# A change to a kernel

A Trainium2 kernel in raw Bass. Each change is traced through the code before it is run; then its result is given, and at the end why.

## The inputs

From the reference program:

~~~python
D_MODEL = 1024
BATCH = 1
SEQ = 256
DEPTH = 1
CTX_LEN = 256
GRID_W = 64
HEAD_DIM = 64
GQA_HEADS = 8
GQA_KV_HEADS = 2
GQA_GROUP = GQA_HEADS // GQA_KV_HEADS
DIFF_HEADS = 4
DIFF_V_DIM = 2 * HEAD_DIM
MIX_WIDTH = GQA_HEADS * HEAD_DIM + DIFF_HEADS * DIFF_V_DIM
A_Q_COLS = GQA_HEADS * HEAD_DIM
A_KV_COLS = GQA_KV_HEADS * HEAD_DIM
B_QK_COLS = DIFF_HEADS * 2 * HEAD_DIM
B_V_COLS = DIFF_HEADS * DIFF_V_DIM
QKV_COLS = A_Q_COLS + 2 * A_KV_COLS + 2 * B_QK_COLS + B_V_COLS
Q_BLOCK = 128
ROPE_THETA = 10000.0
N_EXPERTS = 32
TOP_K = 4
D_FF = D_MODEL
SWIGLU_ALPHA = 1.702
SWIGLU_LIMIT = 7.0
EXPERT_BLOCK = 128
N_MOD = 6
EPS = 1e-6
DEPTH_2 = 2
N_MIXERS = 2
N_RET = (DEPTH_2 + 1) // 2
N_S5 = DEPTH_2 // 2
RET_HEADS = 4
RET_DK = D_MODEL // RET_HEADS
RET_DV = 2 * RET_DK
RET_QK = RET_HEADS * RET_DK
RET_V = RET_HEADS * RET_DV
RET_PROJ = 2 * RET_QK + 2 * RET_V
RET_CHUNK = 128
ROPE_BASE = 10000.0
S5_GROUP = 16
S5_GROUPS = D_MODEL // S5_GROUP
S5_STATE = 64
def setup_inputs(seed=0):
    out = dict(first_inputs(seed))
    for name, value in second_inputs(seed + 1).items():
        if name != "x":
            out[name + "_2"] = value
    return out
def setup_inputs(seed=0):
    import zlib
    import numpy as np
    out = dict(_drawn_inputs(seed))
    spreads = {}
    factors = {'g_attn': 3.538,
     'gqa_q_norm': 8.0,
     'gqa_k_norm': 8.0,
     'b_router': 3.978,
     'b_in': 8.0,
     'b_out': 8.0,
     's5_lam_re_2': 64.0,
     's5_log_dt_2': 16.211,
     's5_b_re_2': 25.743,
     's5_b_im_2': 24.979,
     's5_c_re_2': 23.706,
     's5_c_im_2': 28.024,
     'ffn_conv_b_2': 5.172,
     'final_norm_g_2': 7.944,
     'diff_subln': 3.825,
     's5_lam_im_2': 5.839}
    for name, (base, spread) in spreads.items():
        noise = np.random.default_rng([zlib.crc32(name.encode()), seed]).standard_normal(out[name].shape)
        drawn = base * np.exp(spread * noise) if base else spread * noise
        out[name] = __import__('jax').numpy.asarray(drawn.astype(out[name].dtype))
    for name, factor in factors.items():
        out[name] = (out[name] * factor).astype(out[name].dtype)
    return out
~~~

## The kernel

This version passes the check below. Parts that the changes do not touch are left out, as marked.

~~~python
from contextlib import ExitStack
import numpy as np
import concourse.bass as bass
from concourse import mybir
F32 = mybir.dt.float32
I32 = mybir.dt.int32
U32 = mybir.dt.uint32
ALU = mybir.AluOpType
ACT = mybir.ActivationFunctionType
AX_X = mybir.AxisListType.X
P = 128
T = 256
TT = T // P
D = 1024
KD = D // P
HD = 64
EPS = 1e-6
N_KEYS = 512
# ... lines 19 to 23 left out
E = 32
TOP_K = 4
CAP = 64
BLOCKS = T // CAP
PAIRS = E // 2
MAX_JOBS = T * TOP_K // CAP
# ... lines 30 to 41 left out
ROUND = 1.5 * 2.0 ** 23
PI2_A = 6.28125
PI2_B = float(np.float32(np.float32((TWO_PI - PI2_A) * 2 ** 20).round() / 2 ** 20))
PI2_C = float(TWO_PI - PI2_A - PI2_B)
PI_IN = 3.1415925
RING = 6
SLAB = 4096
BANK = 512
ARENA = 17100
SMALL = {}
_at = 0
for _name, _width in (
    ("cond", 16), ("b_ada", 48), ("g_attn", 8), ("g_q", 1), ("g_k", 1), ("g_sub", 1), ("g_ffn", 8),
    ("g_final", 8), ("b_in", E * 16), ("cond2", 8), ("b_ada2", 96), ("lam_re", S5_PAIRS),
    ("lam_im", S5_PAIRS), ("log_dt", S5_PAIRS), ("s5_d", 8), ("conv_w", 2 * 3 * KF),
    ("conv_b", 2 * KF), ("g_final2", 8), ("dlam", 4 * HD), ("b_router", E),
):
    SMALL[_name] = (_at, _width)
    _at += _width
N_SMALL = _at
CONST = {}
_at = 0
for _name, _width in (
    ("ident", P), ("ones", P), ("head_ones", P), ("rope_perm", P), ("rope_cos", T), ("rope_sin", T),
    ("before", P), ("pick", P), ("slots", (BLOCKS + 1) * CAP), ("experts", E), ("inv_freq", 1), ("in_mask", 2),
    ("state_mask", 2), ("eps", 1), ("decay", RET_HEADS * 2 * T),
):
    CONST[_name] = (_at, _width)
    _at += _width
N_CONST = _at
def constants():
    c = np.zeros((P, N_CONST), np.float32)
    def put(name, a):
        at, width = CONST[name]
        c[:, at:at + width] = np.asarray(a, np.float32).reshape(P, width)
    p = np.arange(P)
    put("ident", np.eye(P))
    put("ones", np.ones((P, P)))
    put("head_ones", (p[:, None] // HD) == (p[None, :] // HD))
# ... lines 81 to 84 left out
    put("rope_perm", perm)
    n_freq = HD // 4
    inv = (np.float32(10000.0) ** (-np.arange(n_freq, dtype=np.float32) / n_freq)).astype(np.float32)
    t = np.arange(T)
    place = np.where((p[:, None] % HD) < 32, t[None] // 64, t[None] % 64).astype(np.float32)
    ang = (place * inv[p % 16][:, None]).astype(np.float32).astype(np.float64)
    put("rope_cos", np.cos(ang))
    put("rope_sin", np.sin(ang))
    put("before", p[:, None] < p[None, :])
    put("pick", (p[:, None] % 32 == p[None, :]) & (p[None, :] < 2))
    put("slots", np.broadcast_to(np.arange((BLOCKS + 1) * CAP), (P, (BLOCKS + 1) * CAP)))
    put("experts", np.broadcast_to(np.arange(E), (P, E)))
    half = P
    put("inv_freq", np.float32(10000.0) ** (-np.arange(half, dtype=np.float32) / half))
    put("in_mask", np.stack([(p // GROUP) % 2 == g for g in range(2)], 1))
    put("state_mask", np.stack([p // STATE == g for g in range(2)], 1))
    put("eps", np.full((P, 1), EPS))
    lag = t[None, None, :] - (p[:, None, None] + P * np.arange(2)[None, :, None])
    decay = np.zeros((P, RET_HEADS, 2, T))
    for h in range(RET_HEADS):
        log_gamma = np.log1p(-2.0 ** (-5.0 - h))
        decay[:, h] = np.where(lag >= 0, np.exp(log_gamma * np.maximum(lag, 0)), 0.0) / 16.0
    put("decay", decay)
# ... lines 108 to 123 left out
def plan():
# ... lines 125 to 133 left out
    def modulation(keys, first=None, flush=True):
        for i, key in enumerate(keys):
            slab(key, 1)
            before = keys[i - 1] if i else first
            if before:
                chunk(("cols", before))
# ... lines 140 to 152 left out
    before = None
    for j in range(12):
        n = 2 if j < 8 else 1
        modulation(ada[:n], before, flush=False)
        before = ada[n - 1]
# ... lines 158 to 164 left out
    chunk(("cols", before))
# ... lines 166 to 179 left out
    before = None
    for step in RET_STEPS:
        if step[0] == "ada2":
            modulation([step], before, flush=False)
            before = step
        else:
            chunk(step)
    chunk(("cols", before))
# ... lines 188 to 214 left out
    def mark(self, ins):
        ins.then_inc(self.sem, 1)
        self.n += 1
    def link(self, ins):
        self.mark(ins)
        self.eng.wait_ge(self.sem, self.base + self.n)
def transformer_blocks_kernel(nc, small, const, xT, cT, pos, w_ada, w_qkv, w_o, w_router, w_in,
# ... lines 222 to 224 left out
    with ctx:
        def sb(name, shape, dt=F32):
            return ctx.enter_context(nc.sbuf_tensor(name, shape, dt))
        def sem(name):
            return ctx.enter_context(nc.semaphore(name))
# ... lines 230 to 234 left out
        rstd = sb("rstd", [P, 4, T])
# ... lines 236 to 241 left out
        arena = sb("arena", [P, ARENA])
        psum = ctx.enter_context(nc.psum_tensor("psum", [P, 8, BANK], F32))
        def con(name, *dims):
            at, width = CONST[name]
            return consts[:, at:at + width]
        def sml(name):
            at, width = SMALL[name]
            return smalls[:, at:at + width]
        def flat(ap):
            return ap.rearrange("p a b -> p (a b)")
        class Carve:
            def __init__(self, at=0):
                self.at = at
            def __call__(self, *shape):
                n = int(np.prod(shape))
                a = arena[:, self.at:self.at + n]
                self.at += n
                assert self.at <= ARENA, self.at
                if len(shape) == 2:
                    return a.rearrange("p (a b) -> p a b", b=shape[1])
                if len(shape) == 3:
                    return a.rearrange("p (a b c) -> p a b c", b=shape[1], c=shape[2])
                return a
        cut = Carve()
# ... lines 266 to 269 left out
        rope_t = cut(2, BANK)
# ... lines 271 to 279 left out
        cut = Carve()
        h_moe = cut(KD, T)
        h_tok = cut(TT, D)
        y_moe = cut(KD, T)
        x_e = cut(KD, P)
        h_cat = cut(4, BANK)
# ... lines 286 to 288 left out
        y_slot = cut(D)
        g_slot = cut(T)
        sel = cut(TT, P)
        gsel = cut(TT, P)
        bias = cut(2, 16)
        flags = cut(BLOCKS - 1, E)
        cum = cut((BLOCKS - 1) * E)
        jobs_f = cut(MAX_JOBS + 3)
        jobs = cut(MAX_JOBS + 3).bitcast(I32)
        w_rt = cut(KD, E)
        b_out_sb = cut(D)
        logits = cut(TT, E)
        top = cut(TT, 8)
# ... lines 302 to 308 stand in the diff
        gates_t = cut(T)
        count = tiny[:, 400:432]
        gate_sum = tiny[:, 434:438]
        cut = Carve()
        h2 = cut(KD, T)
        after_h2 = cut.at
        rq = cut(8, T)
        rk = cut(8, T)
        rv = cut(TT, 2048)
# ... lines 318 to 324 left out
        after_decay = con("decay")
        cut = Carve(after_h2)
        val = cut(KF, T)
        after_val = cut.at
        conv = after_decay[:, 0:4 * T].rearrange("p (a b) -> p a b", b=2 * T)
        conv_t = after_decay[:, 4 * T:8 * T].rearrange("p (a b) -> p a b", b=2 * T)
        cut = Carve(after_val)
        cos_t = cut(S5_PAIRS, P)
        sin_t = cut(S5_PAIRS, P)
        tab_t = cut(BANK)
        tab_u = cut(BANK)
        cut = Carve(after_h2)
        u5 = cut(KD, T)
        gl = cut(KD, T)
        z_place = cut(3, BANK)
        assert cut.at <= after_val
        y5 = h2
        z1 = z_place[:, 0, :]
        z2 = flat(rstd[:]).rearrange("p (a b) -> p a b", b=BANK)
# ... lines 344 to 347 left out
        at = CONST["rope_perm"][0]
        assert CONST["inv_freq"][0] - at >= S5_PAIRS * 32
        c_neg = consts[:, at:at + S5_PAIRS * 32].rearrange("p (a b) -> p a b", b=32)
# ... lines 351 to 375 left out
        h_ready = sem("h_ready")
# ... lines 377 to 394 left out
        mask_ready = sem("mask_ready")
# ... lines 396 to 432 left out
        class ExpertSems:
            def __init__(self, tag, halves, base):
                self.halves, self.base = halves, base
                self.product_ready = sem(f"product_ready{tag}")
                self.h_copied = sem(f"h_copied{tag}")
# ... lines 438 to 440 left out
                self.gates_copied = sem(f"gates_copied{tag}")
                self.y_copied = sem(f"y_copied{tag}")
# ... lines 443 to 455 left out
        def source(key):
            kind, s = (key, 0) if isinstance(key, str) else (key[0], key[-1])
            if kind == "ada":
                return cols(w_ada, BANK * s, BANK * s + BANK)
            if kind == "ada2":
                return cols(w_ada2[key[1]], BANK * s, BANK * s + BANK)
            if kind in QKV_COLS:
                return cols(w_qkv, *QKV_COLS[kind])
            if kind in ("wo0", "wo1"):
                n = int(kind[2])
                return cols(w_o, BANK * n, BANK * n + BANK)
# ... lines 467 to 500 left out
        MAPS = []
# ... lines 502 to 527 left out
        H_BASE = {0: 0, 1: 8, 2: 16, 4: 24, 5: 32, 6: 40, 7: 48}
# ... lines 529 to 593 left out
        def _(pe):
# ... lines 595 to 606 left out
            def features(key, rhs, per_chunk, k_tiles=KD, m_tiles=4, first=None):
                arrived(key)
                w = slab(key)
                for m in range(m_tiles):
# ... lines 611 to 613 left out
                    width = BANK // per_chunk
                    for k in range(k_tiles):
# ... lines 616 to 618 left out
                        n, at = r.shape[-1], (m % per_chunk) * width
# ... lines 620 to 638 left out
            def h_tiles(i):
                return lambda k: pe.wait_ge(h_ready, H_BASE[i] + k + 1)
# ... lines 641 to 649 left out
            def modulation_cols(key):
                begin(("cols", key))
                copied(pe, (key, 0))
                for m in range(4):
                    ins = nc.tensor.matmul(bank(("cols", key))[:, m * P:m * P + P],
                                           rows_of(key)[:, m * P:m * P + P], con("pick"),
                                           start=True, stop=True)
                end(ins)
            def modulation(keys, cond, before=None, flush=True):
                for key in keys:
                    modulation_rows(key, cond(key))
                    if before:
                        modulation_cols(before)
                    before = key
                if flush:
                    modulation_cols(before)
                return before
# ... lines 667 to 672 left out
            pe.wait_ge(h_ready, 8)
# ... lines 674 to 690 left out
            for i in range(3):
                begin(("qknorm", i))
                pe.wait_ge(qk_square, 1 if i < 2 else 2)
                end(nc.tensor.matmul(bank(("qknorm", i)), con("head_ones"), flat(sq[:, 2 * i:2 * i + 2, :]),
# ... lines 695 to 697 left out
            for t in range(KEY_TILES):
# ... lines 699 to 703 left out
                for i in ROPES_AFTER[t]:
# ... lines 705 to 712 left out
                    end(nc.tensor.matmul(bank(("rope", i))[:, 0:src.shape[-1]], con("rope_perm"), src,
# ... lines 714 to 718 left out
            def scores(u):
# ... lines 720 to 723 left out
                tile, part, kt, b = MAPS[u]
                nc.tensor.matmul(psum[:, 4 + u % 2, :], q_all[part:part + HD, tile, b * P:b * P + P],
                                 k_all[part:part + HD, kt, :], start=True, stop=True
                                 ).then_inc(scores_ready, 1)
            def turn(n, maps):
# ... lines 729 to 731 left out
                for kt in range(KEY_TILES):
                    for u in maps:
                        ins = nc.tensor.matmul(psum[:, 6 + n % 2, kt * P:kt * P + P],
# ... lines 735 to 738 left out
            before = None
            scores(0)
            scores(1)
            for j in range(12):
                u0, n0 = (2 * j, 2 * j) if j < 8 else (16 + 4 * (j - 8), 16 + 2 * (j - 8))
                if j < 8:
# ... lines 745 to 749 left out
                    before = modulation(ada[:2], conds, before, flush=False)
# ... lines 751 to 761 left out
                else:
# ... lines 763 to 767 left out
                    before = modulation(ada[:1], conds, before, flush=False)
# ... lines 769 to 777 left out
            modulation_cols(before)
# ... lines 779 to 793 left out
            for i in range(2):
                pe.wait_ge(qk_square, 3 + i)
                nc.tensor.matmul(psum[:, 4 + i, :], con("ones"), flat(sq[:, 2 * i:2 * i + 2, :]),
# ... lines 797 to 800 left out
            pe.wait_ge(mix_ready, 1)
            for n in range(2):
                for m in (0, 2):
                    wo_tile(n, m, 4, KD)
                    wo_tile(n, m + 1, 0, KD)
# ... lines 806 to 814 stand in the diff
            end(ins)
            for c in range(4):
                begin(("htok", c))
                for m in range(4):
                    k = 4 * (c % 2) + m
                    ins = nc.tensor.matmul(bank(("htok", c))[:, m * P:m * P + P],
                                           h_moe[:, k, (c // 2) * P:(c // 2) * P + P], con("ident"),
# ... lines 822 to 824 left out
            pe.wait_ge(mask_ready, 1)
            b = bank(("pos", 0))
            nc.tensor.matmul(b[:, 0:E], con("before"), mask[:, 0, :], start=True, stop=True)
            nc.tensor.matmul(b[:, E:2 * E], con("ones"), mask[:, 0, :], start=True, stop=False)
            nc.tensor.matmul(b[:, E:2 * E], con("before"), mask[:, 1, :], start=False, stop=True)
# ... lines 830 to 835 stand in the diff
            end(ins)
            for c in range(4):
                begin(("bout", c))
                if c == 0:
                    pe.wait_ge(bout_in, 16)
                    copied(pe, ("gates", 0))
                for m in range(2):
                    k = 2 * c + m
                    ins = nc.tensor.matmul(half(("bout", c), m), b_out_sb[0:E, k * P:k * P + P],
                                           gates_t[0:E, :], start=True, stop=True)
# ... lines 846 to 848 left out
            def gather(s, n):
                width = CAP * s.halves
                pe.wait_ge(s.sel_ready, n)
                for c in range(2):
                    for m in range(4):
                        k = 4 * c + m
                        for t in range(TT):
                            ins = nc.tensor.matmul(psum[:, c, m * P:m * P + width],
                                                   h_tok[:, t, k * P:k * P + P], sel[:, t, 0:width],
# ... lines 858 to 870 stand in the diff
                width = CAP * s.halves
                def product(p, act):
                    for e in range(s.halves):
                        full(s.halves * p + e)
# ... lines 875 to 891 stand in the diff
                product(1, x_e)
                turn_h(0)
                product(2, x_e)
                turn_h(1)
                product(3, x_e)
                turn_h(2)
                turn_h(3)
                gather(s, i + 2)
# ... lines 900 to 906 stand in the diff
                product(4, lin)
                pe.wait_ge(s.gates_copied, i + 1)
                product(5, lin)
            def last_scatter(s, n):
                pe.wait_ge(s.y_copied, n * 2 + 2)
                scatter(s, 0, n * 4 + 1)
            gather(moe, 1)
            with pe.Fori(0, PAIRS) as i:
# ... lines 915 to 917 left out
                experts(moe, i, full, lambda j: (SLABS_1 + j) % RING)
# ... lines 919 to 921 left out
            with pe.If(n_jobs > 0):
                gather(again, 1)
                with pe.Fori(0, n_jobs) as i:
                    experts(again, i, lambda j: pe.wait_ge(again_full[j], i * 16 + 16), lambda j: j)
# ... lines 926 to 933 left out
            for s in range(4):
                arrived(("rv", s))
                tokens(("rv", s), lambda k, t: h2[:, k, t * P:t * P + P], TT, BANK)
# ... lines 937 to 939 left out
            before = None
            for step in RET_STEPS:
                kind, h = step[0], step[1]
                if kind == "ada2":
                    before = modulation([step], conds, before, flush=False)
                    continue
                begin(step)
                if kind == "rs":
                    for m in range(TT):
# ... lines 949 to 951 left out
                elif kind == "ro":
                    c = step[2]
                    if c == 0:
                        pe.wait_ge(ret_s, h + 1)
                        if h == 0:
                            for s in range(4):
                                for t in range(TT):
                                    copied(pe, (("rv", s), t))
                    for m in range(2):
                        for t in range(TT):
                            at = h * 512 + (2 * c + m) * P
                            ins = nc.tensor.matmul(half(step, m), rv[:, t, at:at + P],
                                                   rs[:, t * T:t * T + T], start=(t == 0), stop=(t == 1))
                elif kind == "rmean":
                    copied(pe, ("ro", h, 0))
                    copied(pe, ("ro", h, 1))
                    for k in range(4):
                        ins = nc.tensor.matmul(half(step, 0), con("ones"), ro[:, k, :],
                                               start=(k == 0), stop=(k == 3))
                else:
                    pe.wait_ge(ret_sq, h + 1)
                    for k in range(4):
                        ins = nc.tensor.matmul(half(step, 0), con("ones"), sq[:, k, :],
                                               start=(k == 0), stop=(k == 3))
                end(ins)
            modulation_cols(before)
# ... lines 978 to 1005 left out
            for u in range(S5_PAIRS):
# ... lines 1007 to 1015 left out
                for n, (mat, z) in enumerate(terms):
                    ins = nc.tensor.matmul(psum[32 * q:32 * q + 32, 4 + j % 2, 0:T], mat, z,
# ... lines 1018 to 1025 left out
        def _(act):
            own = Steps(act, act_step)
            def norm(i):
# ... lines 1029 to 1046 left out
                nc.scalar.activation(tiny[:, 538:539], con("eps"), ACT.Ln)
            def guesses(pairs, n, signal):
                for out, src in pairs:
                    own.mark(nc.scalar.activation(out, src, ACT.Ln, scale=1.0 / n, bias=con("eps")))
# ... lines 1051 to 1053 left out
            def guess(key, out, width, n, signal):
                read_ready(act, key)
                guesses([(out, bank(key)[:, 0:width])], n, signal)
            def apply(i):
                guess(("norm", i), rstd[:, 0, :], T, D, guess_ready)
                scale_and_shift(i)
            def scale_and_shift(i):
# ... lines 1061 to 1069 left out
                for k in range(KD):
                    act.wait_ge(normed_ready, 4 * i + k // 2 + 1)
                    nc.scalar.activation(out[:, k, :], out[:, k, :], ACT.Identity,
                                         scale=aff[:, row, k:k + 1], bias=shift[:, k:k + 1]
                                         ).then_inc(h_ready, 1)
# ... lines 1075 to 1087 left out
            guess(("norm", 0), rstd[:, 0, :], T, D, guess_ready)
            norm(1)
            act.wait_ge(normed_ready, 4)
            guess(("norm", 1), rstd[:, 0, :], T, D, guess_ready)
# ... lines 1092 to 1097 left out
            def copy(key, out, width=BANK, scale=1.0):
                read_ready(act, key)
                src = bank(key)[:, 0:width]
                if len(out.shape) == 3:
                    src = src.rearrange("p (a b) -> p a b", b=out.shape[2])
# ... lines 1103 to 1117 left out
            for i in range(4):
                copy(("vb", i), v_all[:, i, P:P + BANK])
            def probabilities(u):
# ... lines 1121 to 1123 left out
                nc.scalar.activation(probs[:, u % 4, :], psum[:, 4 + u % 2, :], ACT.Exp,
                                     bias=soft[:, u, 0:1], scale=ATT_SCALE, accum_out=soft[:, u, 1:2]
                                     ).then_inc(probs_ready, 1)
            def copy_turned(n):
# ... lines 1128 to 1141 left out
                dst = p_t[:, slot, :].rearrange("p (k t) -> p k t", t=T)[:, :, b * P:b * P + P]
                src = psum[:, 6 + n % 2, :].rearrange("p (k t) -> p k t", t=P)
                nc.scalar.activation(dst, src, ACT.Copy).then_inc(pt_ready, 1)
# ... lines 1145 to 1165 left out
            guesses([(y, psum[:, 4 + i, :]) for i, y in enumerate(QK_RSTD[:2])], P, qk_guess)
            norm(2)
            apply(2)
            for c in range(4):
                copy(("htok", c), h_tok[:, c // 2, BANK * (c % 2):BANK * (c % 2) + BANK])
            act.wait_ge(top_ready, 1)
            nc.scalar.activation(top_e[:, :, 0:TOP_K], top_e[:, :, 0:TOP_K], ACT.Exp).then_inc(top_exp, 1)
            read_ready(act, ("gates", 0))
            read_done(nc.scalar.activation(gates_t[0:E, :], bank(("gates", 0))[0:E, 0:T], ACT.Copy), ("gates", 0))
            def copy_bank(s, out, src, signal):
                nc.scalar.activation(out, src, ACT.Copy).then_inc(signal, 1)
            def gathered(s, base):
                width = CAP * s.halves
                for c in range(2):
                    act.wait_ge(s.gather_ready, base + (c + 1))
                    copy_bank(s, x_e[:, 4 * c:4 * c + 4, 0:width],
                              psum[:, c, :].rearrange("p (a b) -> p a b", b=P)[:, :, 0:width], s.x_copied)
            def experts(s, i):
# ... lines 1184 to 1199 stand in the diff
            act.wait_ge(over_ready, 1)
            n_jobs = act.value_load(jobs[0:1, MAX_JOBS + 2:MAX_JOBS + 3], min_val=0, max_val=MAX_JOBS)
            with act.If(n_jobs > 0):
                gathered(again, 0)
                with act.Fori(0, n_jobs) as i:
                    experts(again, i)
# ... lines 1206 to 1214 left out
            for s in range(4):
                for t in range(TT):
                    copy((("rv", s), t), rv[:, t, BANK * s:BANK * s + BANK])
# ... lines 1218 to 1238 left out
            for step in RET_STEPS:
# ... lines 1240 to 1252 left out
                elif kind == "rvar":
                    guess(step, rstd[:, 0, :], T, 512, ret_guess)
# ... lines 1255 to 1309 left out
        def _(dve):
# ... lines 1311 to 1319 left out
            def norm(i):
# ... lines 1321 to 1323 left out
                read_done(refine(half(key, 0), rstd[:, 0, :], rstd[:, 1, :], rstd[:, 2, :], D, guess_ready, i + 1), key)
                copied(dve, key)
                for n in range(4):
                    V.tensor_tensor(out[:, 2 * n:2 * n + 2, :], src[:, 2 * n:2 * n + 2, :],
                                    over_tiles(rstd[:, 0, :], 2), ALU.mult).then_inc(normed_ready, 1)
            own.mark(V.memset(cond32[:], 0.0))
            own.link(V.memset(cond32_2[:], 0.0))
            for n, (name, dst, w) in enumerate((("cond", cond32, 2), ("cond2", cond32_2, 1))):
# ... lines 1332 to 1334 left out
                V.tensor_scalar(dst[:, :, 0:w], t.rearrange("p (k c) -> p k c", c=w), 0.5, None, ALU.mult
# ... lines 1336 to 1339 left out
            V.tensor_reduce(lam[:, 0:2], lam_prod, AX_X, ALU.add).then_inc(lam_sum, 1)
            def modulation(key):
# ... lines 1342 to 1344 left out
                if key[0] == "ada":
                    b = sml("b_ada")[:, 4 * s:4 * s + 4].unsqueeze(2).to_broadcast([P, 4, 2])
                    ins = V.tensor_tensor(mod[:, 4 * s:4 * s + 4, :], src[:, :, 0:2], b, ALU.add)
                else:
                    at = 48 * key[1] + 4 * s
                    ins = V.tensor_tensor(mod2[:, key[1], 4 * s:4 * s + 4], src[:, :, 0],
                                          sml("b_ada2")[:, at:at + 4], ALU.add)
# ... lines 1352 to 1376 left out
            for n_done, i in enumerate(i for after in ROPES_AFTER for i in after):
                key = ("rope", i)
                read_ready(dve, key)
                if i < 4:
                    dst, ps = q_all[:, 2 * i:2 * i + 2, :], two(bank(key))
                    n = 2
                else:
                    dst, ps = k_all[:, i - 4:i - 3, T:N_KEYS], bank(key)[:, 0:T].unsqueeze(1)
                    n = 1
                t = rope_t[:, 0, 0:n * T].rearrange("p (a b) -> p a b", b=T)
                own.mark(V.tensor_tensor(dst, dst, over_tiles(con("rope_cos"), n), ALU.mult))
                ins = V.tensor_tensor(t, ps, over_tiles(con("rope_sin"), n), ALU.mult)
# ... lines 1389 to 1391 left out
                V.tensor_tensor(dst, dst, t, ALU.add).then_inc(q_ready, 1)
                dve.wait_ge(q_ready, n_done + 1)
            def maximum(u):
                dve.wait_ge(scores_ready, u + 1)
                own.link(V.tensor_reduce(soft[:, u, 2:3], psum[:, 4 + u % 2, :], AX_X, ALU.max))
                V.tensor_scalar(soft[:, u, 0:1], soft[:, u, 2:3], -ATT_SCALE, None, ALU.mult).then_inc(max_ready, 1)
            def factor(u):
# ... lines 1399 to 1404 left out
                V.tensor_scalar(diag[:, u % 4, :], con("ident"), soft[:, u, 3:4], None, ALU.mult
# ... lines 1406 to 1429 left out
            for i in range(2):
                y = QK_RSTD[i]
                dve.wait_ge(onorm_ready, i + 1)
                own.link(refine(psum[:, 4 + i, :], y, rope_t[:, 0, :], rope_t[:, 1, :], P, qk_guess, 4 + i))
# ... lines 1434 to 1462 left out
            read_done(V.tensor_tensor(logits, bank(key)[:, 0:TT * E].rearrange("p (a b) -> p a b", b=E),
                                      over_tiles(sml("b_router"), TT), ALU.add), key)
            copied(dve, key)
            for t in range(TT):
                own.link(V.max(top[:, t, :], logits[:, t, :]))
                own.link(V.max_index(top_i[:, t, :].bitcast(U32), top[:, t, :], logits[:, t, :]))
# ... lines 1469 to 1497 stand in the diff
                                            scalar=1.0, in1=mask, op0=ALU.add, op1=ALU.mult))
            ins = V.tensor_scalar(slot_of, slot_of, -1.0, None, ALU.add)
            read_done(ins, key)
            copied(dve, key)
# ... lines 1502 to 1507 left out
            def one(e):
                return slice(e, e + 1) if isinstance(e, int) else bass.ds(e, 1)
            def block_slots(b):
                at = b * CAP
                return con("slots")[:, at:at + CAP] if isinstance(b, int) else con("slots")[:, bass.ds(at, CAP)]
            def select(s, experts_of, b):
                for h in range(s.halves):
                    for t in range(TT):
                        ins = V.tensor_scalar(sel[:, t, CAP * h:CAP * h + CAP], block_slots(b),
                                              slot_of[:, t, one(experts_of[h])], None, ALU.is_equal)
                ins.then_inc(s.sel_ready, 1)
            def add_scattered(s, base):
                for c in range(4):
                    dve.wait_ge(s.x_ready, base + (c + 1))
                    V.tensor_tensor(y_moe[:, 2 * c:2 * c + 2, :], y_moe[:, 2 * c:2 * c + 2, :],
                                    two(psum[:, 6 + c % 2, :]), ALU.add).then_inc(s.x_free[c % 2], 1)
            def experts(s, i, experts_of, b, next_experts, next_b):
# ... lines 1525 to 1535 stand in the diff
                    step.mark(ins)
                dve.wait_ge(s.step, step.base + step.n)
                select(s, next_experts, next_b)
                for c in range(4):
                    dve.wait_ge(s.x_ready, i * 8 + (c + 1))
                    dst = (glu if c < 2 else lin)[:, 4 * (c % 2):4 * (c % 2) + 4, 0:width]
                    src = psum[:, 6 + c % 2, :].rearrange("p (a b) -> p a b", b=P)[:, :, 0:width]
                    bb = bias[:, 0:s.halves, 4 * c:4 * c + 4].rearrange("p e k -> p k e")
                    V.tensor_tensor(dst.rearrange("p k (e n) -> p k e n", n=CAP),
                                    src.rearrange("p k (e n) -> p k e n", n=CAP),
                                    bb.unsqueeze(3).to_broadcast([P, 4, s.halves, CAP]), ALU.add
# ... lines 1547 to 1551 left out
                    if c == 1:
                        V.tensor_scalar(glu[:, :, 0:width], glu[:, :, 0:width], LIMIT, None, ALU.min
                                        ).then_inc(s.glu_ready, 1)
                t_e, g_e, l_e = tanh_e[:, :, 0:width], glu[:, :, 0:width], lin[:, :, 0:width]
# ... lines 1556 to 1560 left out
                add_scattered(s, i * 8 + 4)
                assert step.n == STEPS_OF[s.halves]
            def last_scattered(s, n):
                for c in range(2):
                    dve.wait_ge(s.x_free[c], n * 4 + 1)
# ... lines 1566 to 1572 stand in the diff
                for c in range(2):
                    dve.sem_inc(s.x_free[c], 1)
                if s.base:
                    dve.sem_inc(s.product_ready, s.base)
                for c in range(2):
                    dve.sem_inc(s.y_copied, 1)
            own.link(V.memset(y_slot, 0.0))
            start(moe)
            select(moe, (0, 1), 0)
            for b in range(1, BLOCKS):
                own.mark(V.tensor_scalar(flags[:, b - 1, :], count, float(CAP * b), None, ALU.is_gt))
            dve.wait_ge(dve_step, own.n)
            n_flags = (BLOCKS - 1) * E
            own.link(V.tensor_tensor_scan(out=cum, data0=con("ones")[:, 0:n_flags], data1=flat(flags), initial=0.0,
# ... lines 1587 to 1589 left out
            own.link(V.tensor_tensor(cmp, over_tiles(cum, n_list),
                                     con("slots")[:, 0:n_list].unsqueeze(2).to_broadcast([P, n_list, n_flags]),
                                     ALU.is_le))
            own.mark(V.tensor_reduce(jobs_f[:, 0:n_list], cmp, AX_X, ALU.add))
            own.link(V.tensor_copy(jobs_f[:, n_list:n_list + 1], cum[:, n_flags - 1:n_flags]))
            V.tensor_copy(jobs, jobs_f).then_inc(over_ready, 1)
            with dve.Fori(0, PAIRS) as i:
                n = ((i + 1) % PAIRS) * 2
                experts(moe, i, (i * 2, i * 2 + 1), 0, (n, n + 1), 0)
# ... lines 1599 to 1601 left out
            with dve.If(n_jobs > 0):
                def job_at(i):
                    job = dve.value_load(jobs[0:1, bass.ds(i, 1)], min_val=0, max_val=(BLOCKS - 1) * E)
                    return (job % E,), job // E + 1
                start(again)
                select(again, *job_at(0))
                with dve.Fori(0, n_jobs) as i:
                    experts(again, i, *job_at(i), *job_at(i + 1))
# ... lines 1610 to 1620 left out
            def reduce_angle(a, n, sin_out, cos_out):
                own.link(V.tensor_scalar(n, a, float(1 / TWO_PI), ROUND, ALU.mult, ALU.add))
                own.link(V.tensor_scalar(n, n, ROUND, None, ALU.subtract))
                for part in (PI2_A, PI2_B, PI2_C):
                    own.link(V.scalar_tensor_tensor(out=a, in0=n, scalar=-part, in1=a, op0=ALU.mult, op1=ALU.add))
# ... lines 1626 to 1631 left out
            own.link(V.tensor_scalar(rk[:, 0, :], rk[:, 0, :], con("inv_freq"), None, ALU.mult))
            reduce_angle(rk[:, 0, :], rk[:, 1, :], rot[:, 0, T:2 * T], rot[:, 0, 0:T]).then_inc(angle_ready, 1)
            dve.wait_ge(sin_ready, 2)
            for n, (name, dst) in enumerate((("rq", rq), ("rk", rk))):
                for h in range(RET_HEADS):
# ... lines 1637 to 1643 left out
                    own.mark(V.tensor_tensor(dst[:, 2 * h, :], a[:, 0, :], b[:, 1, :], ALU.subtract))
                    V.tensor_tensor(dst[:, 2 * h + 1, :], a[:, 1, :], b[:, 0, :], ALU.add).then_inc(ret_qk, 1)
# ... lines 1646 to 1683 left out
            before = None
            for step in RET_STEPS:
                kind, h = step[0], step[1]
                key = step
                if kind == "ada2":
                    if before:
                        modulation(before)
                    before = step
                elif kind == "rs":
# ... lines 1693 to 1695 left out
                    mask_h = con("decay")[:, 2 * T * h:2 * T * h + 2 * T]
# ... lines 1697 to 1699 left out
                elif kind == "rmean":
                    read_ready(dve, key)
                    own.link(V.tensor_scalar(rstd[:, 3, :], half(key, 0), 1.0 / 512, None, ALU.mult))
                    ins = V.tensor_tensor(ro, ro, over_tiles(rstd[:, 3, :], 4), ALU.subtract)
# ... lines 1704 to 1706 left out
                elif kind == "rvar":
                    read_ready(dve, key)
                    read_done(refine(half(key, 0), rstd[:, 0, :], rstd[:, 1, :], rstd[:, 2, :], 512, ret_guess,
                                     h + 1), key)
                    copied(dve, key)
                    own.link(V.tensor_tensor(ro, ro, over_tiles(rstd[:, 0, :], 4), ALU.mult))
# ... lines 1713 to 1716 left out
            modulation(before)
# ... lines 1718 to 1867 left out
        def _(pool):
# ... lines 1869 to 1872 left out
            pool.dma_start(b_out_sb[0:E, :], b_out).then_inc(bout_in, 16)
# ... lines 1874 to 1926 left out
def kernel(**inputs):
# ... lines 1928 to 1941 left out
    parts = {
# ... lines 1943 to 1985 left out
~~~

## The check

Each version is built for the chip and then run in the instruction-level simulator with its race detector on. The run must end, and the outputs must be finite and agree with the reference within bounds. A version can fail by a data race, a semaphore race, a deadlock, NaN or inf, wrong values, a read of memory that it has not written, or a refusal by the build. The simulator fills memory that was never written with NaN and refuses most reads of bytes that still belong to an earlier tile.

## Change 1, to the kernel above

~~~diff
--- before.py
+++ after.py
@@ -302,7 +302,7 @@
         top_i = cut(TT, 8)
         top_f = cut(TT, 8)
         top_e = cut(TT, 8)
-        onehot = cut(2, E)
+        onehot = [rstd[:, n, :].rearrange("p (t r e) -> p t r e", t=TT, r=TOP_K) for n in range(2)]
         mask = cut(TT, E)
         gate = cut(TT, E)
         slot_of = cut(TT, E)
@@ -806,9 +806,10 @@
             norm(2)
             begin(("router", 0))
             pe.wait_ge(router_in, 16)
-            pe.wait_ge(h_ready, H_BASE[2] + 8)
             for t in range(TT):
                 for k in range(KD):
+                    if t == 0:
+                        pe.wait_ge(h_ready, H_BASE[2] + k + 1)
                     ins = nc.tensor.matmul(bank(("router", 0))[:, t * E:t * E + E],
                                            h_moe[:, k, t * P:t * P + P], w_rt[:, k, :],
                                            start=(k == 0), stop=(k == KD - 1))
@@ -830,6 +831,7 @@
             nc.tensor.matmul(b[:, 2 * E:3 * E], con("ones"), mask[:, 0, :], start=True, stop=False)
             end(nc.tensor.matmul(b[:, 2 * E:3 * E], con("ones"), mask[:, 1, :], start=False, stop=True))
             begin(("gates", 0))
+            pe.wait_ge(mask_ready, 2)
             for t in range(TT):
                 ins = nc.tensor.matmul(bank(("gates", 0))[0:E, t * P:t * P + P], gate[:, t, :],
                                        con("ident"), start=True, stop=True)
@@ -858,13 +860,12 @@
                                                    start=(t == 0), stop=(t == TT - 1))
                     ins.then_inc(s.gather_ready, 1)
             def scatter(s, at, free_at):
-                width = CAP * s.halves
                 for c in range(4):
                     pe.wait_ge(s.x_free[c % 2], free_at + c // 2)
                     for m in range(2):
                         k = 2 * c + m
                         ins = nc.tensor.matmul(psum[:, 6 + c % 2, m * T:m * T + T],
-                                               y_slot[0:width, k * P:k * P + P], g_slot[0:width, :],
+                                               y_slot[:, k * P:k * P + P], g_slot,
                                                start=True, stop=True)
                     ins.then_inc(s.x_ready, 1)
             def experts(s, i, full, ring_slot):
@@ -875,17 +876,20 @@
                     for k in range(KD):
                         for e in range(s.halves):
                             w = in_ring(ring_slot(s.halves * p + e), source("wo0"))
-                            ins = nc.tensor.matmul(psum[CAP * e:CAP * e + CAP, p, :],
-                                                   act[:, k, CAP * e:CAP * e + CAP], w[:, k, :],
-                                                   start=(k == 0), stop=(k == KD - 1))
+                            at = CAP * (e if s.halves == 2 else k % 2)
+                            ins = nc.tensor.matmul(psum[at:at + CAP, p, :], act[:, k, CAP * e:CAP * e + CAP],
+                                                   w[:, k, :], start=(k < 3 - s.halves),
+                                                   stop=(k >= KD - 3 + s.halves))
                     ins.then_inc(s.product_ready, 1)
                 def turn_h(c):
                     pe.wait_ge(s.h_copied, i * 4 + (c + 1))
                     pe.wait_ge(s.x_free[c % 2], i * 4 + (c // 2 + 1))
                     for m in range(4):
-                        ins = nc.tensor.matmul(psum[:, 6 + c % 2, m * P:m * P + width],
-                                               h_cat[0:width, c, m * P:m * P + P],
-                                               con("ident")[0:width, 0:width], start=True, stop=True)
+                        parts = [slice(0, P)] if s.halves == 2 else [slice(0, CAP), slice(CAP, P)]
+                        for part in parts:
+                            ins = nc.tensor.matmul(psum[:, 6 + c % 2, m * P:m * P + width],
+                                                   h_cat[part, c, m * P:m * P + P], con("ident")[part, part],
+                                                   start=(part == parts[0]), stop=(part == parts[-1]))
                     ins.then_inc(s.x_ready, 1)
                 pe.wait_ge(s.x_copied, i * 2 + 2)
                 product(0, x_e)
@@ -900,7 +904,7 @@
                 pe.wait_ge(s.y_copied, i * 2 + 2)
                 scatter(s, 4, i * 4 + 3)
                 for t in range(TT):
-                    ins = nc.tensor.matmul(psum[0:width, 2, t * P:t * P + P], gsel[:, t, 0:width],
+                    ins = nc.tensor.matmul(psum[:, 2, t * P:t * P + P], gsel[:, t, :],
                                            con("ident"), start=True, stop=True)
                 ins.then_inc(s.gates_turned, 1)
                 pe.wait_ge(s.act_ready, i + 1)
@@ -1184,16 +1188,16 @@
                 width = CAP * s.halves
                 for c in range(4):
                     act.wait_ge(s.product_ready, i * 6 + (s.base + c + 1))
-                    copy_bank(s, h_cat[0:width, c, :], psum[0:width, c, :], s.h_copied)
+                    copy_bank(s, h_cat[:, c, :], psum[:, c, :], s.h_copied)
                 act.wait_ge(s.glu_ready, i + 1)
                 nc.scalar.activation(tanh_e[:, :, 0:width], glu[:, :, 0:width], ACT.Tanh, scale=ALPHA / 2
                                      ).then_inc(s.tanh_ready, 1)
                 gathered(s, i * 2 + 2)
                 act.wait_ge(s.gates_turned, i + 1)
-                copy_bank(s, g_slot[0:width, :], psum[0:width, 2, 0:T], s.gates_copied)
+                copy_bank(s, g_slot, psum[:, 2, 0:T], s.gates_copied)
                 for c in range(2):
                     act.wait_ge(s.product_ready, i * 6 + (s.base + 4 + c + 1))
-                    copy_bank(s, y_slot[0:width, BANK * c:BANK * c + BANK], psum[0:width, 4 + c, :], s.y_copied)
+                    copy_bank(s, y_slot[:, BANK * c:BANK * c + BANK], psum[:, 4 + c, :], s.y_copied)
             gathered(moe, 0)
             with act.Fori(0, PAIRS) as i:
                 experts(moe, i)
@@ -1469,29 +1473,24 @@
             own.link(V.tensor_copy(top_f, top_i.bitcast(U32)))
             V.tensor_tensor(top_e[:, :, 0:TOP_K], top[:, :, 0:TOP_K],
                             top[:, :, 0:1].to_broadcast([P, TT, TOP_K]), ALU.subtract).then_inc(top_ready, 1)
+            shape = [P, TT, TOP_K, E]
+            def of_choices(a):
+                return a[:, :, 0:TOP_K].unsqueeze(3).to_broadcast(shape)
+            def sum_choices(out, a):
+                return V.tensor_reduce(out, a.rearrange("p t r e -> p t e r"), AX_X, ALU.add)
+            own.link(V.tensor_tensor(onehot[0], con("experts").unsqueeze(1).unsqueeze(1).to_broadcast(shape),
+                                     of_choices(top_f), ALU.is_equal))
+            sum_choices(mask, onehot[0]).then_inc(mask_ready, 1)
             dve.wait_ge(top_exp, 1)
             own.link(V.tensor_reduce(gate_sum[:, 0:2], top_e[:, :, 0:TOP_K], AX_X, ALU.add))
             own.link(V.reciprocal(gate_sum[:, 2:4], gate_sum[:, 0:2]))
-            for t in range(TT):
-                own.link(V.tensor_scalar(top_e[:, t, 0:TOP_K], top_e[:, t, 0:TOP_K], gate_sum[:, 2 + t:3 + t],
-                                         None, ALU.mult))
-            for t in range(TT):
-                for r in range(TOP_K):
-                    dst = mask[:, t, :] if r == 0 else onehot[:, 0, :]
-                    dst_g = gate[:, t, :] if r == 0 else onehot[:, 1, :]
-                    own.mark(V.tensor_scalar(dst, con("experts"), top_f[:, t, r:r + 1], None, ALU.is_equal))
-                    own.link(V.tensor_scalar(dst_g, con("experts"), top_f[:, t, r:r + 1],
-                                             top_e[:, t, r:r + 1], ALU.is_equal, ALU.mult))
-                    if r:
-                        own.mark(V.tensor_tensor(mask[:, t, :], mask[:, t, :], onehot[:, 0, :], ALU.add))
-                        ins = V.tensor_tensor(gate[:, t, :], gate[:, t, :], onehot[:, 1, :], ALU.add)
-                        if t == TT - 1 and r == TOP_K - 1:
-                            ins.then_inc(mask_ready, 1)
-                        else:
-                            own.link(ins)
+            own.link(V.tensor_tensor(top_e[:, :, 0:TOP_K], top_e[:, :, 0:TOP_K],
+                                     gate_sum[:, 2:4].unsqueeze(2).to_broadcast([P, TT, TOP_K]), ALU.mult))
+            own.link(V.tensor_tensor(onehot[1], onehot[0], of_choices(top_e), ALU.mult))
+            sum_choices(gate, onehot[1]).then_inc(mask_ready, 1)
             key = ("pos", 0)
             read_ready(dve, key)
-            dve.wait_ge(mask_ready, 1)
+            dve.wait_ge(mask_ready, 2)
             b = bank(key)
             own.mark(V.tensor_copy(count, b[:, 2 * E:3 * E]))
             own.link(V.scalar_tensor_tensor(out=slot_of, in0=b[:, 0:2 * E].rearrange("p (a b) -> p a b", b=E),
@@ -1525,11 +1524,11 @@
                 width = CAP * s.halves
                 step = Steps(dve, s.step, i * STEPS_OF[s.halves])
                 dve.wait_ge(s.product_ready, i * 6 + (s.base + 1))
-                for h in range(s.halves):
+                for h in range(2):
+                    e = one(experts_of[h % s.halves])
                     for t in range(TT):
                         step.mark(V.tensor_scalar(gsel[:, t, CAP * h:CAP * h + CAP], block_slots(b),
-                                                  slot_of[:, t, one(experts_of[h])],
-                                                  gate[:, t, one(experts_of[h])], ALU.is_equal, ALU.mult))
+                                                  slot_of[:, t, e], gate[:, t, e], ALU.is_equal, ALU.mult))
                 for h in range(s.halves):
                     ins = V.tensor_copy(bias[:, h, :], sml("b_in").rearrange("p (e k) -> p e k", k=16)
                                         [:, one(experts_of[h]), :].rearrange("p a k -> p (a k)"))
@@ -1566,7 +1565,7 @@
                 add_scattered(s, n * 8)
                 for c in range(2):
                     dve.wait_ge(s.x_free[c], n * 4 + 3)
-            STEPS_OF = {2: 9, 1: 6}
+            STEPS_OF = {2: 9, 1: 8}
             def start(s):
                 ins = V.memset(g_slot, 0.0)
                 own.link(ins)
~~~

### Trace

1. The diff, in order.
   - `onehot` leaves the arena and becomes two [P,2,4,32] views of `rstd` rows 0 and 1. Later carves move down 64 words.
   - The router wait on `h_ready` moves into the k loop.
   - The gates matmul gains `pe.wait_ge(mask_ready, 2)`.
   - `scatter` uses all 128 rows of `y_slot` and `g_slot`.
   - `product` splits K over column halves when `halves` is 1, in banks 0 to 5.
   - `turn_h` adds two 64-row transposes in banks 6 and 7.
   - The gates transpose and the ACT copies cover all 128 partitions.
   - The routing block becomes broadcast operations; `mask_ready` now reaches 2.
   - `gsel` is written for both halves, and `STEPS_OF[1]` goes from 6 to 8.

2. `rstd` is [P,4,256], and 2*4*32 = 256, so each view fits one row exactly. Rows 0 and 1 were last used by `norm(2)`: ACT's guess writes row 0, DVE refines it, and DVE's normalising multiplies read it. The one-hot write follows these on DVE after several `own.link` waits. Does ACT write `rstd` during routing? After `apply(2)` it prints `htok`, `Exp`, the gates copy and `gathered`, none of which names `rstd`. The next printed guess is downstream of the experts. This closes.

3. Removing `cut(2, E)` moves `mask`, `gate`, `slot_of`, `gates_t` and any carve after them down 64 words. All are fp32 and stay aligned, and the total of this phase's carve falls. The older phase's bytes there belong to attention, whose consumers precede `norm(2)`, and `mask` is written after that.

4. Router: `H_BASE[2]` is 16, so t=0 waits 17, 18, ..., 24. The ACT loop writes `out[:, k, :]` over all T tokens and increments once per k. At t=1 every k has been waited for.

5. Routing values. `onehot[0]` compares experts with `top_f` over [P,2,4,32]; `own.link` makes its completion visible before the reduce. `sum_choices` reduces r in the order p t e r and gives [P,2,32]. The operands have three free dimensions, as does the existing `tensor_tensor` for the expert bias, and all are fp32. Top experts are distinct, so the mask is 0 or 1. Then `top_e` is multiplied by `gate_sum[:, 2:4]`, linked; `onehot[1]` is linked; the reduce writes `gate`. The values equal those of the old loop.

6. `mask_ready`: the first increment belongs to the mask reduce and the second to the gate reduce, both on DVE in order. PE waits for 1 before reading `mask` and for 2 before reading `gate`. DVE waits for 2 before computing `slot_of`. DVE's intervening `top_exp` wait depends on ACT, which depends on `top_ready` and on the htok copies. PE issues htok before its mask wait, so no cycle appears.

7. `product` with `halves` 2: `at` is 64e, start is k<1 and stop is k>=7, as before. With `halves` 1: k=0 goes to partitions 0:64, k=1 to 64:128, and so on to k=6 and k=7. Start holds for k=0 and 1, stop for 6 and 7. Would the start at k=1 clear the first half's bits? The Trainium skill's PSUM page says the zero region is the bank times the quadrants written, so quadrants 0 and 1 keep theirs. The increment sits on k=7; the skill's tensor engine page says matmuls complete in program order, so k=6 is covered.

8. `h_cat` for a job now holds even-k sums in rows 0:64 and odd-k sums in 64:128, all written by `psum[:, c, :]`. `turn_h` multiplies each half by its own 64x64 identity block into the same 64 columns: first with start, then accumulating with stop. For m=0 the columns are 0:64, for m=3 they are 384:448. The start at m=1 clears bits, but m=0 has already finished accumulating. The sum is the full product, and DVE reads only `0:width`.

9. Could those two transposes collide? They have K=64 at rows 0 and 64, hence different row tiles, and target one bank and the same quadrants with no wait between them. The Trainium skill's PSUM page says different row tiles may not access one bank at the same time and that software must keep them apart, with an error at 4 or more columns; here there are 64. This is a real hazard on silicon, confined to the overflow path. No printed line separates the two matmuls. They are both PE instructions in queue order, which gives correct sums if executed one after another. Whether the race detector models row-tile overlap within PE is not shown. The suspicion stays open.

10. Second product: `y_slot` rows 0:64 and 64:128 are partial outputs for the same slots. The scatter therefore needs the same gates in both halves. `for h in range(2)` with `experts_of[h % s.halves]` writes both from expert 0, and the full transpose fills `psum[:, 2, 0:256]`. The contraction over 128 rows adds both partials under equal gates. `sel` stays 64 wide for gathering, so tokens are not doubled.

11. Stale rows at the first job: `start(again)` clears all of `g_slot`, while `y_slot` was filled over 128 rows by the pair loop. Zero times finite data is zero. `last_scattered` has DVE consume the earlier scatter before that memset.

12. Step counts: `halves` 1 now has 4 `gsel` marks and 1 bias mark. The old total of 6 was 2+1+3, so the new one is 4+1+3 = 8, matching `STEPS_OF`; `halves` 2 stays 4+2+3 = 9. For i=0, 1 and 2 the bases are 0, 8 and 16. `gsel` is rewritten after product 0 of this trip, which PE issues after the preceding trip's gates transpose.

13. Bank reuse: product 2 writes bank 2 after `gates_copied` of the preceding trip. Products 4 and 5 follow `y_copied`, and `turn_h` waits for `h_copied`. The wider copies carry the same increments, so these waits cover the new partitions too.

14. The routing rewrite, the counts and the split-K arithmetic all hold. The riskiest new access is the accumulating pair in `turn_h`. Its arithmetic closes with `start=(part == parts[0])` and PE's queue order, but the row-tile overlap is not closed by a wait. The forecast is a pass, with a PSUM conflict as the main alternative.

Verdict before the run: it passes the check (chance of passing: 70 in 100).

### Result

The version failed with a data race.

~~~text
PsumBankConflict: PSUM bank conflict (core 0): PE WRITE(psum) and the earlier PE WRITE(psum) both use PSUM bank 6, partitions 0-31, and nothing orders them: the earlier instruction is PE instruction #3078 and engine PE is only synchronized with PE instructions through #3069. PSUM collision: two Tensor Engine matmuls from different row tiles (stationary operands at SBUF partitions 0 and 64, tiling mode 64x128) write the same PSUM bank quadrant (partitions 0-127 and 0-127) without ordering. The PE array runs different row tiles of one tiling mode concurrently; on trn2 this is NRT error 1004 (PSUM_COLLISION) at 4 or more fp32 columns per matmul and silently wrong sums at 1-2 columns.
Prior Instruction I-1903 :  PE Matmult wait:S[turned_free_again_0]>=R[PE_tmp_1899] out=[dt.float32@psum_set+3072:[[4096, 128], [1, 64]]] in=[dt.float32@consts_set:[[3686, 64], [1, 64]], dt.float32@arena_set+7168:[[17100, 64], [1, 128]]] start_tensor_calc=True stop_tensor_calc=False tile_size=(64, 128) tile_position=(0, 0) 
Current Instruction I-1904 :  PE Matmult out=[dt.float32@psum_set+3072:[[4096, 128], [1, 64]]] in=[dt.float32@consts_set+235968:[[3686, 64], [1, 64]], dt.float32@arena_set+1101568:[[17100, 64], [1, 128]]] start_tensor_calc=False stop_tensor_calc=True tile_size=(64, 128) tile_position=(64, 0) 
~~~

## Trying a fix

Step 9 found this: I-1903 at `tile_position=(0, 0)` and I-1904 at `(64, 0)` are `turn_h`'s two `part` matmuls into bank 6. A repair must keep the accumulation in one row tile: contract all 128 rows twice, letting `ident`'s column halves choose the rows.

~~~diff
--- before.py
+++ after.py
@@ -889,5 +889,5 @@
                         for part in parts:
                             ins = nc.tensor.matmul(psum[:, 6 + c % 2, m * P:m * P + width],
-                                                   h_cat[part, c, m * P:m * P + P], con("ident")[part, part],
+                                                   h_cat[:, c, m * P:m * P + P], con("ident")[:, part],
                                                    start=(part == parts[0]), stop=(part == parts[-1]))
                     ins.then_inc(s.x_ready, 1)
~~~

Both matmuls now start at partition 0 with 128 rows, so queue order suffices. Columns 0:64 of `ident` select the even-k rows and columns 64:128 the odd-k rows; their sum keeps shape [128, 64]. All of `h_cat` is written and finite, so the zero products add nothing. With `halves` 2 the operands are unchanged, and no count or space changes. The remaining risk is a later fault in the overflow path that the conflict hid. Chance of passing: 90 in 100.

The patched version passed the check.

The pass confirms that with both matmuls on one row tile the conflict is gone and the outputs agree; it was not run on a chip. The patch cures the fault and keeps the split of K, giving up two separate 64-row tiles. "A repair must keep the accumulation in one row tile" is too strong: a completion wait between the two matmuls would also order them. No other printed place needs mending.

## Why change 1 failed

Different row tiles may not write one PSUM bank and quadrant at once, and PE queue order does not prevent it: the skill's PSUM page gives this rule. It measured error 1004 at 4 or more columns, so the same error is to be expected on a chip; this kernel was not run on one. Before the change, one matmul over `h_cat[0:width, c, m * P:m * P + P]` left no second row tile here.

The trace in hindsight. Step 9 named the right lines and the right rule, and left the suspicion open because the detector's treatment of row tiles within PE was not shown. Its remark that both matmuls sit "in queue order, which gives correct sums if executed one after another" is true only under its own condition.

The code does not provide that condition. The skill's tensor engine page says matmuls of different row groups run concurrently, with starts about 4 ns apart, and the PSUM page leaves the ordering to software. The only waits in `turn_h` stand before the m loop.

Step 8's sums, "first with start, then accumulating with stop", assume serial execution outright, as does its remark that "m=0 has already finished accumulating". Step 14 repeats the error where it says that the arithmetic "closes with `start=(part == parts[0])` and PE's queue order": queue order does not keep two row tiles apart. It then forecast a pass with an acknowledged hazard open. In the patched version both matmuls use one row tile, and the same sums hold by queue order.

Step 7's split is different: there K stays at 128 rows and the output partitions change, so no second row tile arises. The step counts of step 12 (4+1+3 and 4+2+3) agree with `STEPS_OF`.

To carry over. When two matmuls of one tiling mode take their contraction rows from different row tiles and write one PSUM bank and quadrant, whether they accumulate into the same columns or write disjoint ones, look for something that orders them, because PE queue order alone does not do so across row tiles of one tiling mode.
